# A change to a kernel

A Trainium2 kernel in raw Bass for eight cores. Each change is traced through the code before it is run; then its result is given, and at the end why.

## The inputs

From the reference program:

~~~python
D_MODEL = 1024
BATCH = 1
SEQ = 512
DEPTH = 1
BRANCH_WIDTH = D_MODEL // 2
A_DK = 64
A_DV = 2 * A_DK
A_HEADS = BRANCH_WIDTH // A_DV
A_QK = A_HEADS * 2 * A_DK
B_DK = 64
B_DV = 64
B_HEADS = BRANCH_WIDTH // B_DV
B_GROUPS = 2
B_HPG = B_HEADS // B_GROUPS
CMP_LEN = 32
CMP_STRIDE = 16
SLC_LEN = 64
SLC_TOPK = 16
WIN = 512
PHI_HIDDEN = 256
N_NSA_BRANCH = 3
C_WIDTH = BRANCH_WIDTH
C_WINDOWS = (2, 4, 8, 16)
C_GROUPS = len(C_WINDOWS)
C_GDIM = C_WIDTH // C_GROUPS
N_BRANCH = 3
Q_BLOCK = 128
EPS = 1e-6
NEG_INF = -1e30
BIG = 1e30
SPLIT_SIZES = (A_QK, A_QK, BRANCH_WIDTH, BRANCH_WIDTH,
               B_HEADS * B_DK, N_NSA_BRANCH * 2 * B_GROUPS * B_DK,
               B_HEADS * N_NSA_BRANCH, BRANCH_WIDTH,
               C_WIDTH, C_WIDTH,
               N_BRANCH * D_MODEL)
N_IN = sum(SPLIT_SIZES)
kernel_name = 'hybrid_diff_nsa_pool_block'
_drawn_inputs = setup_inputs
def setup_inputs(seed: int = 0) -> dict:
    key = jax.random.key(seed)
    ks = jax.random.split(key, 20)
    L, D = DEPTH, D_MODEL
    nrm = lambda k, shape, s: jax.random.normal(k, shape, jnp.float32) * s
    return {
        'x': nrm(ks[0], (BATCH, SEQ, D), 1.0),
        'norm_g': 1.0 + nrm(ks[1], (L, D), 0.1),
        'w_in': nrm(ks[2], (L, D, N_IN), D ** -0.5),
        'a_q_g': 1.0 + nrm(ks[3], (L, A_DK), 0.1),
        'a_k_g': 1.0 + nrm(ks[4], (L, A_DK), 0.1),
        'a_lam': nrm(ks[5], (L, 4, A_DK), 0.1),
        'a_subln_g': 1.0 + nrm(ks[6], (L, A_DV), 0.1),
        'b_q_g': 1.0 + nrm(ks[7], (L, B_DK), 0.1),
        'b_k_g': 1.0 + nrm(ks[8], (L, N_NSA_BRANCH, B_DK), 0.1),
        'b_cmp_pos': nrm(ks[9], (L, 2, CMP_LEN, B_DK), 0.1),
        'b_phi_w1': nrm(ks[10], (L, 2, CMP_LEN * B_DK, PHI_HIDDEN), (CMP_LEN * B_DK) ** -0.5),
        'b_phi_w2': nrm(ks[11], (L, 2, PHI_HIDDEN, B_DK), PHI_HIDDEN ** -0.5),
        'c_w': nrm(ks[12], (L, C_GROUPS, C_GDIM, C_GDIM), C_GDIM ** -0.5),
        'c_scale': 1.0 + nrm(ks[13], (L, C_WIDTH), 0.1),
        'w_branch': nrm(ks[14], (L, N_BRANCH, BRANCH_WIDTH, D), BRANCH_WIDTH ** -0.5),
        'w_out': nrm(ks[15], (L, D, D), D ** -0.5),
    }
def setup_inputs(seed=0):
    import zlib
    import numpy as np
    out = dict(_drawn_inputs(seed))
    spreads = {}
    factors = {'a_lam': 17.954, 'b_q_g': 8.0, 'b_k_g': 8.0, 'b_cmp_pos': 6.185, 'a_k_g': 2.889}
    for name, (base, spread) in spreads.items():
        noise = np.random.default_rng([zlib.crc32(name.encode()), seed]).standard_normal(out[name].shape)
        drawn = base * np.exp(spread * noise) if base else spread * noise
        out[name] = __import__('jax').numpy.asarray(drawn.astype(out[name].dtype))
    for name, factor in factors.items():
        out[name] = (out[name] * factor).astype(out[name].dtype)
    return out
~~~

## The kernel

This version passes the check below. Parts that the changes do not touch are left out, as marked.

~~~python
import math
from contextlib import ExitStack
import numpy as np
import concourse.bass as bass
from concourse import mybir
F32, F32R, BF16 = mybir.dt.float32, mybir.dt.float32r, mybir.dt.bfloat16
ALU, ACT, AX = mybir.AluOpType, mybir.ActivationFunctionType, mybir.AxisListType
P = 128
NCORES = 8
EPS, NEG = 1e-6, -1e30
G, HALO = 2, 16
CMP_STRIDE = 16
LAM_INIT = 0.8 - 0.6 * math.exp(-0.3 * 0)
def hybrid_trunk(nc, xT, xoT, xo, gT, qpos, inv_cnt, rows_in, posT, cscaleT, w_in, b_phi_w1, b_phi_w2, c_w,
                 w_branch, w_out, out):
    D, SEQ = xT.shape
    NT, NK = SEQ // P, D // P
    Q = xo.shape[0]
    QH = Q + HALO
    BW = w_branch.shape[1]
    NF = BW // P
    DK = 64
    AH, BH = BW // (2 * DK), BW // DK
    HPG = BH // G
    CP = SEQ // CMP_STRIDE
    NCMP = CP - 1
    CMP_LEN = 2 * CMP_STRIDE
    LP = CMP_LEN // 2
    HID = b_phi_w1.shape[3]
    NH = HID // P
    NG = 3 * BH
    HK = NK // 2
    HALF = HK * BW
    T2_X = 2 * G * SEQ + LP * 2 * G * CP
    N2 = D // BW
    C_AQ, C_AK, C_AV, C_AG, C_BQ = (i * BW for i in range(5))
    C_CMP = 5 * BW
    C_SW = C_CMP + 4 * DK
    C_BBG = C_CMP + 12 * DK
    C_BG = C_BBG + NG
    C_CU, C_CG, C_MG = C_BG + BW, C_BG + 2 * BW, C_BG + 3 * BW
# ... lines 42 to 46 left out
    SCHEDULE = """
# ... lines 48 to 73 left out
    def parse(text):
        return tuple(int(w) if w.isdigit() else w for w in text.split())
    steps = [parse(t) for t in SCHEDULE.split(",")]
    steps = [s if len(s) > 1 else s + (0,) for s in steps]
    CHUNK_COL = {"aq": C_AQ, "ak": C_AK, "av": C_AV, "bq": C_BQ, "ag": C_AG, "bg": C_BG, "cg": C_CG, "sw": C_SW}
    CHUNK_COL.update({f"mg{b}{n}": C_MG + b * D + n * BW for b in range(3) for n in range(N2)})
    def item(name):
        c, _, h = name.partition(".")
# ... lines 82 to 101 left out
    KV_ITEMS = ["sw.0", "sw.1", "av.0", "av.1", "ak.0", "ak.1", "cmp"]
# ... lines 103 to 107 left out
    NKV, NOWN, NX = 2, 7, 4
    def use_step(i, last):
        if i[0] not in KV_ITEMS:
            return steps.index(("own", i[0]))
        if i[0] == "cmp":
            return steps.index(("cmp", last))
        return steps.index(("kv", i[0].split(".")[0], (NT - 1) * last))
    in_order = [s[1] for s in steps if s[0] in ("split", "load")]
    items = [item(n) for n in in_order]
    NAMES = [i[0] for i in items]
    RING = {r: [n for n, i in enumerate(items) if i[4] == r] for r in ("kv", "own")}
# ... lines 119 to 125 left out
    def chunk_of(name):
        return name.split(".")[0]
    chunks = []
# ... lines 129 to 132 left out
    R_CHUNKS = [c for c in chunks if c in CHUNK_COL or c == "bbg"]
# ... lines 134 to 139 left out
    TR_KINDS = ("sums", "ktr", "qtr", "pt", "gtr", "otr", "htr", "phi2", "kctr", "cpt", "mtr")
# ... lines 141 to 144 left out
        elif s[0] in TR_KINDS:
            tr_jobs.append(s)
    def tiles(kind, *names):
        return [(kind, c, t) for c in names for t in range(NT)]
    UNIT_ORDER = list(range(AH, AH + 2 * HPG)) + list(range(AH))
# ... lines 150 to 170 left out
    with ctx:
        def sem(name):
            return ctx.enter_context(nc.semaphore(name))
        def sb(name, shape, dt, c=ctx):
            return c.enter_context(nc.sbuf_tensor(name, shape, dt))
# ... lines 176 to 182 left out
        WT = sb("WT", [P, NT, Q], F32)
        zq, zg = sb("zq", [P, BW], F32), sb("zg", [P, BW], F32)
        kn, sqk = sb("kn", [P, BW], F32), sb("sqk", [P, BW], F32)
        rall = sb("rall", [P, SEQ], F32)
        S = [sb("S0", [P, BW], F32)] + [vB[:, :, :, :].rearrange("p t b n -> p (t b n)")[:, b * BW:(b + 1) * BW] for b in range(2)]
# ... lines 188 to 194 left out
        zb = sb("zb", [Q, NG], F32)
# ... lines 196 to 203 left out
        PT = sb("PT", [P, 2, NT, HPG, P], F32, early)
# ... lines 205 to 212 left out
        acc = sb("acc", [P, BW], F32, late_a)
# ... lines 214 to 226 left out
        X = sb("X", [P, LP, 2, G * CP], F32, early)
# ... lines 228 to 231 left out
        Y = sb("Y", [P, BW], F32, late_h)
        PTc = sb("PTc", [P, HPG, P], F32, late_h)
        xr = sb("xr", [P, BW], F32, late_h)
# ... lines 235 to 238 left out
        PS = ctx.enter_context(nc.psum_tensor("PS", [P, 8, 512], F32))
        B_KV, B_OWN, B_SC, B_TR, B_PVB = 0, 2, 4, 5, 7
        B_PVA = B_KV + kv_tiles.index(("cmp", 0)) % 2
        NROWS = rows_in.shape[0]
# ... lines 243 to 246 left out
        T2f = T2[:, :, :, :].rearrange("p c g s -> p (c g s)")
        zh = T2f[0:G * CP, 0:2 * HID].rearrange("p (c n) -> p c n", c=2)
        HTk = T2f[:, 2 * HID:2 * HID + NH * G * CP].rearrange("p (n r) -> p n r", n=NH)
        o_ = 2 * HID + NH * G * CP
        HTv = T2f[:, o_:o_ + NH * G * P].rearrange("p (n g r b) -> p n g r b", n=NH, g=G, r=HPG)
        o_ += NH * G * P
        Vrep = T2f[:, o_:o_ + P]
        w2 = T2f[:, o_ + 2 * P:o_ + 2 * P + 2 * NH * DK].rearrange("p (c n d) -> p c n d", c=2, n=NH)
        kcn = T2f[0:G * CP, o_ + P:o_ + P + 2 * DK].rearrange("p (a d) -> p a d", a=2)
        rt, ro, rh, r2d = st[:, 0:NT], st[:, NT:NT + 1], st[0:HALO, 66:67], st[:, 67:67 + NT]
        ssk, rk = st[:, 8:24].rearrange("p (a h) -> p a h", a=2), st[:, 24:40].rearrange("p (a h) -> p a h", a=2)
        negmax, rowsum, scl = st[:, 40:42], st[:, 42:44], st[:, 44:46]
# ... lines 259 to 261 left out
        kss, krs = st[:, 64:65], st[:, 65:66]
        raw_in = [sem(f"raw_in{i}") for i in range(NKV)]
        own_in = [sem(f"own_in{i}") for i in range(NOWN)]
        x_in = [sem(f"x_in{i}") for i in range(NX)]
        gcol_in, consts_in, xo_in, inv_in, w2_in, xr_in, stored = (sem(n) for n in (
            "gcol_in", "consts_in", "xo_in", "inv_in", "w2_in", "xr_in", "stored"))
        hi_first, hi_done, lo_pool, lo_dve = sem("hi_first"), sem("hi_done"), sem("lo_pool"), sem("lo_dve")
        used_kv, used_own = sem("used_kv"), sem("used_own")
        pool_consts, dve_consts = sem("pool_consts"), sem("dve_consts")
        hT_hi_done, hT_lo_done, sqx_done, ssum_done = (sem(n) for n in ("hT_hi_done", "hT_lo_done", "sqx_done", "ssum_done"))
        sqo_done, sso_done, mean_done, r_done, rrow_done, ho_done = (sem(n) for n in (
            "sqo_done", "sso_done", "mean_done", "r_done", "rrow_done", "ho_done"))
        diag_done = sem("diag_done")
        kv_made, kn_done, va_done, t2_done = sem("kv_made"), sem("kn_done"), sem("va_done"), sem("t2_done")
        sq_done, ss_done, rk_done = sem("sq_done"), sem("ss_done"), sem("rk_done")
        tr_made, tr_hi, tr_free = sem("tr_made"), sem("tr_hi"), [sem("tr_free0"), sem("tr_free1")]
        own_summed, own_drained, tanh_done, q_normed = sem("own_summed"), sem("own_drained"), sem("tanh_done"), sem("q_normed")
        lam_s, lam_e, gate_t = sem("lam_s"), sem("lam_e"), sem("gate_t")
        scores, maxed, exped, scaled = sem("scores"), sem("maxed"), sem("exped"), sem("scaled")
        top_out, wt_half = sem("top_out"), sem("wt_half")
        wt_done, pv_made, oa_done, ob_done = sem("wt_done"), sem("pv_made"), sem("oa_done"), sem("ob_done")
        o_done, pooled = sem("o_done"), sem("pooled")
        x_pad, x_made = sem("x_pad"), [sem("x_made_dve"), sem("x_made_pool")]
        t2_half, slcwin_made = sem("t2_half"), sem("slcwin_made")
        kc_ss, kc_rs, kc_done = sem("kc_ss"), sem("kc_rs"), sem("kc_done")
        ptc_zero, merged, out_done = sem("ptc_zero"), sem("merged"), sem("out_done")
        dve_link, act_link, pool_link = sem("dve_link"), sem("act_link"), sem("pool_link")
        def slot_of(n):
            ring = items[n][4]
            i = RING[ring].index(n)
            return i, i % (NKV if ring == "kv" else NOWN), (used_kv if ring == "kv" else used_own)
        def view_of(buf, n):
            kt, nc_ = items[n][2:4]
            return buf[:, slot_of(n)[1], 0:kt * nc_].rearrange("p (k n) -> p k n", k=kt)
        def dve_share(size):
            return size // 2
        def wait_used(eng, name):
            i, _, used = slot_of(NAMES.index(name))
            eng.wait_ge(used, i + 1)
        def wait_kv_all_used(eng):
            eng.wait_ge(used_kv, len(KV_ITEMS))
        def wait_loaded(eng, n):
            i, slot, _ = slot_of(n)
            ring, slots = (raw_in, NKV) if items[n][4] == "kv" else (own_in, NOWN)
            eng.wait_ge(ring[slot], 16 * (i // slots + 1))
        HI_DVE = [n for n in RING["kv"] if NAMES[n] in ("sw.0", "sw.1")]
        def wait_hi(eng, n):
            if n in HI_DVE:
                eng.wait_ge(hi_first, HI_DVE.index(n) + 1)
            else:
                eng.wait_ge(hi_done, [m for m in RING["kv"] if m not in HI_DVE].index(n) + 1)
        def wait_split(eng, n):
            eng.wait_ge(lo_pool, slot_of(n)[0] + 1)
            eng.wait_ge(lo_dve, slot_of(n)[0] + 1)
        def last_item(chunk):
            return [n for n in NAMES if chunk_of(n) == chunk][-1]
        def wait_chunk(eng, chunk):
            wait_used(eng, last_item(chunk))
        def own_bank(chunk):
            return PS[:, B_OWN + chunks.index(chunk) % 2, :]
        def own_halves(chunk, ncols):
            b = own_bank(chunk)
            return b[0:Q, 0:ncols], b[Q:2 * Q, 0:ncols]
        def kv_bank(tile):
            return PS[:, B_KV + kv_tiles.index(tile) % 2, :]
        def wait_kv_made(eng, tile):
            eng.wait_ge(kv_made, kv_tiles.index(tile) + 1)
        def wait_kv_drained(eng, n):
            tile = kv_tiles[n]
            if tile in k_tiles:
                eng.wait_ge(kn_done, k_tiles.index(tile) + 1)
            elif tile in v_tiles:
                eng.wait_ge(va_done, v_tiles.index(tile) + 1)
            else:
                eng.wait_ge(t2_done, tile[1] + 1)
        def tr_bank(job):
            return PS[:, B_TR + tr_jobs.index(job) % 2, :]
        def wait_tr_made(eng, job):
            eng.wait_ge(tr_made, tr_jobs.index(job) + 1)
        def free_tr(ins, job):
            ins.then_inc(tr_free[tr_jobs.index(job) % 2], 1)
        def wait_tr_free(eng, job):
            j = tr_jobs.index(job)
            if j >= 2:
                eng.wait_ge(tr_free[j % 2], j // 2)
        def wait_tr_drained(eng, job):
            j = tr_jobs.index(job)
            eng.wait_ge(tr_free[j % 2], j // 2 + 1)
        TRANSPOSED = {"ktd": "ktr", "qtd": "qtr"}
        def hi_jobs(job):
            return [(TRANSPOSED.get(s[0], s[0]),) + s[1:] for s in steps if s[0] in ("ktd", "qtd", "kctr")].index(job)
        def linker(eng, s):
            n = [0]
            def link(ins):
                n[0] += 1
                ins.then_inc(s, 1)
                eng.wait_ge(s, n[0])
            return link
        def sq_no(job):
            return sq_jobs.index(job)
        LAST_A = sc_jobs.index(("sc", AH - 1)) + 1
        GATED = [c for c in chunks if c in ("ag", "bg", "cg", "phi0", "phi1")]
        NORMED = [s[1] for s in steps if s[0] == "qn" or (s[0] == "gate" and s[1] in GATED)]
        DRAINED = [s[1] for s in steps if s[0] == ("gate" if s[1] in GATED else "drain") and s[1] in chunks]
        MGS = [c for c in chunks if c[:2] == "mg"]
        TANHED = [s[1] for s in steps if s[0] == "gate" and (s[1] in GATED or s[1] in MGS)]
        SUMMED = [c for c in chunks if c in ("aq", "bq", "bbg", "ag", "bg", "cg", "phi0", "phi1") or c in MGS]
        def z_of(chunk):
            return {"aq": zq[0:Q, :], "bq": zq[Q:2 * Q, :], "ag": zg[0:Q, :], "bg": zq[0:Q, :], "cg": zg[Q:2 * Q, :]}[chunk]
        def group_pairs(v):
            return v.rearrange("p (a g d) -> p g a d", g=G, d=DK)
        def cu_views(chunk):
            c = int(chunk[2])
            return U4[:, 2 * c:2 * c + 2, :], own_bank(chunk)[:, 0:2 * QH].rearrange("p (g n) -> p g n", g=2)
        def chunk_sum(chunk):
            if chunk in MGS:
                b, n = int(chunk[2]), int(chunk[3])
                t, b_ = own_halves(chunk, BW)
                return S[b][n * Q:(n + 1) * Q, :], t, b_
            if chunk[:2] == "wb":
                t, b_ = own_halves(chunk, BW)
                n = int(chunk[3])
                return (acc, Y, kn)[int(chunk[2])][n * Q:(n + 1) * Q, :], t, b_
            if chunk == "bbg":
                t, b_ = own_halves(chunk, NG)
                return zb[:, :], t, b_
            if chunk[:3] == "phi":
                t, b_ = own_halves(chunk, HID)
                return zh[:, int(chunk[3]), :], t, b_
            t, b_ = own_halves(chunk, BW)
            if chunk in ("bq", "bg"):
                split = [v.rearrange("p (g a d) -> p g a d", g=G, d=DK) for v in (t, b_)]
                return group_pairs(z_of(chunk)), split[0], split[1]
            return z_of(chunk), t, b_
        block = ctx.enter_context(nc.Block())
        @block.sync
        def _(sp):
            def load(n):
                name, view, kt, ncol, ring = items[n]
                i, slot, _ = slot_of(n)
                if ring == "kv":
                    if i >= NKV:
                        wait_split(sp, RING["kv"][i - NKV])
                    sp.dma_start(view_of(raw, n), view).then_inc(raw_in[slot], 16)
                else:
                    if i >= NOWN:
                        sp.wait_ge(used_own, i - NOWN + 1)
                    sp.dma_start(view_of(own, n), view).then_inc(own_in[slot], 16)
            for i in range(NX):
                m = slice(i * NK // NX, (i + 1) * NK // NX)
                sp.dma_start(xall[:, m, :], xT_k[:, m, :]).then_inc(x_in[i], 16)
                if i % 2 == 1:
                    load(i // 2)
            for n in range(2, len(items)):
                if NAMES[n] == "wo0.1":
                    wait_used(sp, "phi1.1")
                    for h in range(N2):
                        sp.dma_start(xr[h * Q:(h + 1) * Q, :], xo[:, h * BW:(h + 1) * BW]).then_inc(xr_in, 16)
                load(n)
            for n in range(N2):
                sp.wait_ge(out_done, n + 1)
                sp.dma_start(out[:, n * BW:(n + 1) * BW], acc[n * Q:(n + 1) * Q, :]).then_inc(stored, 16)
            sp.wait_ge(stored, 16 * N2)
        NCONST = 16 * 4
        def bc(v, shape):
            while len(v.shape) < len(shape):
                v = v.unsqueeze(len(v.shape))
            return v.broadcast_to(shape)
        def blocks_of(eng, c):
            for g in range(G):
                b = T2[:, c, g, :]
                src = bass.AP(b.tensor, b.offset, [list(b.ap[0]), [2, LP], [CMP_STRIDE, NCMP]])
                ins = eng.tensor_tensor(X[:, :, c, g * CP:g * CP + NCMP], src,
                                        bc(pos[:, c * LP:(c + 1) * LP], [P, LP, NCMP]), ALU.add)
            return ins
        @block.gpsimd
        def _(pool):
# ... lines 439 to 450 left out
            pool.sem_inc(pool_consts, 1)
            def power(dst, src, scale, add, p0=0):
                link(pool.tensor_scalar(dst, src, scale, add, ALU.mult, ALU.add))
                return pool.tensor_tensor(dst, dst, half_pow[p0:p0 + dst.shape[0], :].broadcast_to(list(dst.shape)), ALU.pow)
# ... lines 455 to 504 left out
        def _(act):
            link = linker(act, act_link)
            act.dma_start(gcol[:, :], gT).then_inc(gcol_in, 16)
            for step in steps:
                kind, a = step[0], step[1]
                if kind == "x":
                    act.wait_ge(gcol_in, 16)
                    for k in range(a * HK, (a + 1) * HK):
                        if k % (NK // NX) == 0:
                            act.wait_ge(x_in[k * NX // NK], 16)
                        act.activation(hT_hi[:, k, :], xall[:, k, :], ACT.Copy, scale=gcol[:, k:k + 1]).then_inc(hT_hi_done, 1)
                    if a == 0:
                        act.dma_start(xoh[:, :, :], xoT.rearrange("(k p) t -> p k t", p=P)).then_inc(xo_in, 16)
# ... lines 518 to 527 left out
                elif kind == "split" and a not in HI_DVE:
# ... lines 529 to 531 left out
                    if i >= NKV:
                        act.wait_ge(used_kv, i - NKV + 1)
                    act.activation(kv_hi[:, slot, 0:size], raw[:, slot, 0:size], ACT.Copy).then_inc(hi_done, 1)
                elif kind == "sums":
                    act.wait_ge(lam_s, 1)
                    act.activation(lam2, lam2, ACT.Exp).then_inc(lam_e, 1)
                elif kind == "rrow":
                    for i, dst in enumerate((rall[:, :], r_row[:, :])):
                        wait_tr_made(act, ("rrow", i))
                        link(act.activation(dst, tr_bank(("rrow", i))[:, 0:dst.shape[1]], ACT.Copy))
                        act.sem_inc(tr_free[tr_jobs.index(("rrow", i)) % 2], 1)
                    act.sem_inc(rrow_done, 1)
                elif kind == "kd":
                    tile = (a, step[2])
                    wait_kv_made(act, tile)
                    bank = kv_bank(tile)
                    r = rt[:, step[2]:step[2] + 1]
                    if a != "ak":
                        act.wait_ge(r_done, 1)
                    if a == "av":
                        act.activation(vA[:, step[2], :], bank, ACT.Copy, scale=r).then_inc(va_done, 1)
                        continue
                    parts = bank.rearrange("p (b v n) -> p b v n", b=2, v=2)
                    if a == "sw":
                        act.activation(vB[:, step[2], :, :], parts[:, :, 1, :], ACT.Copy, scale=r)
                    j = sq_no(tile)
                    if j >= 1:
                        act.wait_ge(ss_done, j)
                    if a == "ak":
                        act.activation(sqk[:, :], bank, ACT.Square).then_inc(sq_done, 1)
                    else:
                        act.activation(sqk[:, 0:2 * P].rearrange("p (b n) -> p b n", b=2), parts[:, :, 0, :],
                                       ACT.Square).then_inc(sq_done, 1)
                elif kind == "ktd":
                    step = ("ktr",) + step[1:]
                    wait_tr_made(act, step)
                    ks, nb = (KA_hi, AH) if a == "ak" else (KB_hi, 2)
                    t = step[2]
                    if a == "ak":
                        act.wait_ge(slcwin_made, 1)
                    act.activation(ks[:, :, t * P:(t + 1) * P], tr_bank(step)[:, 0:nb * P].rearrange("p (b s) -> p b s", b=nb),
                                   ACT.Copy).then_inc(tr_hi, 1)
                elif kind == "drain":
                    if a[:2] not in ("wo", "cu", "cw"):
                        wait_chunk(act, a)
                        if a == "bg":
                            wait_tr_drained(act, ("qtr", "aq"))
                        dst, top, _ = chunk_sum(a)
                        if a in MGS and a[2] != "0":
                            act.wait_ge(slcwin_made, 1)
                        if a in R_CHUNKS:
                            act.wait_ge(r_done, 1)
                            act.activation(dst, top, ACT.Copy, scale=ro[0:Q, :]).then_inc(top_out, 1)
                        else:
                            act.activation(dst, top, ACT.Copy).then_inc(top_out, 1)
                elif kind == "qs":
                    act.wait_ge(own_summed, SUMMED.index(a) + 1)
                    j = sq_no(step)
                    if j >= 1:
                        act.wait_ge(ss_done, j)
                    p0 = 0 if a == "aq" else Q
                    act.activation(sqk[p0:p0 + Q, :], z_of(a), ACT.Square).then_inc(sq_done, 1)
                elif kind == "gate":
                    if a in GATED:
                        act.wait_ge(own_summed, SUMMED.index(a) + 1)
                        z = chunk_sum(a)[0] if a[:3] == "phi" else z_of(a)
                        act.activation(own_bank(a)[0:Q, 0:z.shape[1]], z, ACT.Tanh, scale=0.5).then_inc(tanh_done, 1)
                    elif a in MGS:
                        act.wait_ge(own_summed, SUMMED.index(a) + 1)
                        z = chunk_sum(a)[0]
                        act.activation(z, z, ACT.Tanh, scale=0.5).then_inc(tanh_done, 1)
                    elif a == "bbg":
                        act.wait_ge(own_summed, SUMMED.index(a) + 1)
                        n = HPG * 3
                        for g in range(G):
                            ins = act.activation(G3[g * Q:(g + 1) * Q, :, :].rearrange("p a j -> p (a j)"),
                                                 zb[:, g * n:(g + 1) * n], ACT.Tanh, scale=0.5)
                        ins.then_inc(gate_t, 1)
                elif kind == "qtd":
# ... lines 611 to 613 left out
                    src = tr_bank(step)[:, 0:4 * Q].rearrange("p (u q) -> p u q", u=4)
                    act.activation(Q_hi[0:Q, u0:u0 + 4, 0:Q], src[0:Q], ACT.Copy)
                    act.activation(Q_hi[Q:2 * Q, u0:u0 + 4, Q:2 * Q], src[Q:2 * Q], ACT.Copy).then_inc(tr_hi, 1)
                elif kind == "mx":
                    act.wait_ge(maxed, sc_jobs.index(("sc", a)) + 1)
# ... lines 619 to 626 left out
                elif kind == "ptd" and units[a][0] == "A":
# ... lines 628 to 631 left out
                    act.activation(WT[:, :, :], tr_bank(step).rearrange("p (k m q) -> p k m q", k=NT, m=2)[:, :, 0, :],
                                   ACT.Copy).then_inc(wt_half, 1)
                elif kind == "ptd":
                    step = ("pt", a)
# ... lines 636 to 666 left out
                elif kind == "cmpd":
                    act.wait_ge(t2_half, a + 1)
                    act.activation(T2[DK:P, a, :, 0:SEQ - 1], T2[0:DK, a, :, 1:SEQ], ACT.Copy).then_inc(t2_done, 1)
                elif kind == "xb":
                    if a == 1:
# ... lines 672 to 700 left out
        def _(dve):
            link = linker(dve, dve_link)
            def low(dst, src, hi):
                return dve.tensor_tensor(dst, src, hi.bitcast(F32), ALU.subtract)
            for step in steps:
# ... lines 706 to 751 left out
                elif kind == "sums":
# ... lines 753 to 758 left out
                    dve.wait_ge(lam_e, 1)
                    link(dve.tensor_scalar(fac[Q:2 * Q, :], lam2[Q:2 * Q, 1:2], lam2[Q:2 * Q, 0:1], -LAM_INIT, ALU.subtract, ALU.add))
                elif kind == "rdiag":
                    dve.wait_ge(r_done, 1)
                    dve.tensor_tensor(diag, ident[:, :].unsqueeze(1).broadcast_to([P, NT, P]), bc(rt, [P, NT, P]), ALU.mult)
                    dve.tensor_scalar(diag_own[0:Q, HALO:QH], ident[0:Q, 0:Q], ro[0:Q, :], None, ALU.mult)
                    link(dve.tensor_scalar(diag_own[0:HALO, 0:HALO], ident[0:HALO, 0:HALO], rh, None, ALU.mult))
                    dve.sem_inc(diag_done, 1)
                elif kind == "ks":
# ... lines 768 to 772 left out
                    dve.reduce_sum(ssk[:, j % 2, 0:nh], sqk[:, 0:nh * DK].rearrange("p (h d) -> p h d", d=DK), AX.X).then_inc(ss_done, 1)
                elif kind == "kn":
                    tile = (a, step[2])
                    j, m = sq_no(tile), k_tiles.index(tile)
                    dve.wait_ge(rk_done, j + 1)
                    if m >= 1:
                        wait_tr_made(dve, ("ktr",) + k_tiles[m - 1])
                    bank = kv_bank(tile)
                    if a == "ak":
                        dve.tensor_tensor(kn[:, :].rearrange("p (h d) -> p h d", d=DK), bank.rearrange("p (h d) -> p h d", d=DK),
                                          bc(rk[:, j % 2, :], [P, BH, DK]), ALU.mult).then_inc(kn_done, 1)
                    else:
                        v = kn[:, 0:2 * P].rearrange("p (b g d) -> p b g d", b=2, d=DK)
                        src = bank.rearrange("p (b v g d) -> p b v g d", b=2, v=2, d=DK)
                        for b in range(2):
                            ins = dve.tensor_tensor(v[:, b], src[:, b, 0], bc(rk[:, j % 2, b * G:(b + 1) * G], [P, G, DK]), ALU.mult)
                        link(ins)
                        dve.tensor_tensor(v, v, kgain[:, 1:3, :].unsqueeze(2).broadcast_to([P, 2, G, DK]), ALU.mult).then_inc(kn_done, 1)
                elif kind == "ktd":
                    step = ("ktr",) + step[1:]
                    dve.wait_ge(tr_hi, hi_jobs(step) + 1)
                    hi, lo, nb = (KA_hi, KA_lo, AH) if a == "ak" else (KB_hi, KB_lo, 2)
                    sl = slice(step[2] * P, (step[2] + 1) * P)
                    free_tr(low(lo[:, :, sl], tr_bank(step)[:, 0:nb * P].rearrange("p (b s) -> p b s", b=nb), hi[:, :, sl]), step)
                elif kind == "drain":
                    if a[:2] not in ("wo", "cu", "cw"):
                        dve.wait_ge(top_out, [c for c in chunks if c[:2] not in ("wo", "cu", "cw")].index(a) + 1)
                        dst, _, bot = chunk_sum(a)
                    if a in SUMMED:
                        if a in R_CHUNKS:
                            for d, b in ([(dst[:, g], bot[:, g]) for g in range(G)] if a in ("bq", "bg") else [(dst, bot)]):
                                ins = dve.scalar_tensor_tensor(d, b, ro[Q:2 * Q, :], d, ALU.mult, ALU.add)
                            ins.then_inc(own_summed, 1)
                        else:
                            dve.tensor_tensor(dst, bot, dst, ALU.add).then_inc(own_summed, 1)
                        dve.wait_ge(own_summed, SUMMED.index(a) + 1)
                        if a not in GATED:
                            dve.sem_inc(own_drained, 1)
                    elif a[:2] == "cu":
                        u, src = cu_views(a)
                        wait_chunk(dve, a)
                        dve.wait_ge(scores, LAST_A)
                        dve.wait_ge(rrow_done, 1)
                        link(dve.tensor_tensor(u, src, r_row[:, :].unsqueeze(1).broadcast_to([P, 2, QH]), ALU.mult))
                        dve.sem_inc(own_drained, 1)
                    elif a == "cw":
                        wait_chunk(dve, a)
                        wait_tr_drained(dve, ("gtr", "cg"))
                        src = own_bank(a)[:, 0:NF * Q].rearrange("p (g t) -> p g t", g=NF)
                        link(dve.tensor_tensor(oCf[:, :, :], src, gCT[:, :, :], ALU.mult))
                        dve.sem_inc(own_drained, 1)
                        dve.sem_inc(o_done, 1)
                    elif a[:2] == "wb":
                        link(dve.tensor_tensor(dst, bot, dst, ALU.add))
                        dve.sem_inc(own_drained, 1)
                    else:
                        n = int(a[2])
                        rows_ = slice(n * Q, (n + 1) * Q)
                        wait_chunk(dve, a)
                        top, bot = own_halves(a, BW)
                        dve.wait_ge(xr_in, 16 * N2)
                        link(dve.tensor_tensor(acc[rows_, :], top, xr[rows_, :], ALU.add))
                        dve.tensor_tensor(acc[rows_, :], bot, acc[rows_, :], ALU.add).then_inc(out_done, 1)
                elif kind == "qs":
                    j = sq_no(step)
                    p0 = 0 if a == "aq" else Q
                    dve.wait_ge(sq_done, j + 1)
                    dve.wait_ge(rk_done, j - 1)
                    dve.reduce_sum(ssk[p0:p0 + Q, j % 2, :], sqk[p0:p0 + Q, :].rearrange("p (h d) -> p h d", d=DK),
                                   AX.X).then_inc(ss_done, 1)
                elif kind == "gate":
                    if a in GATED:
                        z = chunk_sum(a)[0] if a[:3] == "phi" else z_of(a)
                        dve.wait_ge(tanh_done, TANHED.index(a) + 1)
                        link(dve.scalar_tensor_tensor(z, own_bank(a)[0:Q, 0:z.shape[1]], 1.0, z, ALU.add, ALU.mult))
                        dve.sem_inc(own_drained, 1)
                        dve.sem_inc(q_normed, 1)
                elif kind == "qn":
                    j = sq_no(("qs", a))
                    p0 = 0 if a == "aq" else Q
                    z = z_of(a).rearrange("p (h d) -> p h d", d=DK)
                    dve.wait_ge(rk_done, j + 1)
                    link(dve.tensor_tensor(z, z, bc(rk[p0:p0 + Q, j % 2, :], [Q, BH, DK]), ALU.mult))
                    if a == "aq":
                        link(dve.tensor_tensor(z, z, again[0:Q, :].unsqueeze(1).broadcast_to([Q, BH, DK]), ALU.mult))
                    dve.sem_inc(q_normed, 1)
                elif kind == "qtd":
                    step = ("qtr",) + step[1:]
# ... lines 861 to 865 left out
                elif kind == "gates":
                    v = G3[:, :, :].rearrange("p a j -> p (a j)")
                    dve.wait_ge(gate_t, 1)
                    link(dve.tensor_scalar(v, v, 1.0, 0.5, ALU.add, ALU.mult))
                    link(dve.tensor_tensor(G3[:, :, 0], G3[:, :, 0], hascmp.broadcast_to([P, HPG]), ALU.mult))
                elif kind == "mx":
# ... lines 872 to 882 left out
                elif kind == "ptd" and units[a][0] == "A":
                    step = ("pt", a)
                    dve.wait_ge(wt_half, a + 1)
                    src = tr_bank(step).rearrange("p (k m q) -> p k m q", k=NT, m=2)
                    link(dve.tensor_tensor(WT[:, :, :], WT[:, :, :], src[:, :, 1, :], ALU.add))
# ... lines 888 to 953 left out
                elif kind == "ob":
                    dve.wait_ge(pv_made, AH + 1)
                    wait_tr_drained(dve, ("gtr", "bg"))
                    o = PS[:, B_PVB, :].rearrange("p (a g q) -> p a g q", a=HPG, g=G)
                    for g in range(G):
# ... lines 959 to 962 left out
                elif kind in ("merge", "merge1"):
# ... lines 964 to 966 left out
                    for n in ns:
                        dve.wait_ge(tanh_done, TANHED.index(f"mg{b}{n}") + 1)
                    link(dve.scalar_tensor_tensor(y, S[b][rows_, :], 1.0, y, ALU.add, ALU.mult))
                    if b:
# ... lines 971 to 973 left out
        def _(pe):
            pe.wait_ge(pool_consts, 1)
            def stationary(name, k):
                c = chunk_of(name)
                half = int(name.split(".")[1]) if "." in name else 0
                if c[:3] == "phi":
                    return X[:, half * LP // 2 + k, int(c[3]), :]
                if c[:2] == "wb":
                    return oT[int(c[2])][:, k, :]
                if c[:2] == "wo":
                    return mT[:, half * HK + k, :]
                return ho[:, half * HK + k, HALO:QH]
            def own_piece(name):
                n, c = NAMES.index(name), chunk_of(name)
                w = view_of(own, n)
                kt, ncol = items[n][2:4]
                first, last = name in (c, f"{c}.0"), name == last_item(c)
                bank = own_bank(c)
                wait_loaded(pe, n)
                if first:
                    if chunks.index(c) >= 2:
                        pe.wait_ge(own_drained, DRAINED.index(chunks[chunks.index(c) - 2]) + 1)
                    if c[:2] == "wb":
                        if c[2] == "0":
                            wait_tr_drained(pe, ("otr", 0))
# ... lines 999 to 1002 left out
                    elif c[:3] == "phi":
                        pe.wait_ge(x_pad, 1)
                        pe.wait_ge(x_made[int(c[3])], 1)
                    elif c == "cw":
                        pe.wait_ge(pooled, 1)
                    elif c[:2] != "wo":
                        pe.wait_ge(ho_done, 1)
                if c[:2] == "wo":
                    wait_tr_drained(pe, ("mtr", int(name.split(".")[1])))
                if c[:2] == "cu":
                    for g in range(2):
                        for k in range(kt):
                            ins = pe.matmul(bank[:, g * QH:(g + 1) * QH], w[:, k, g * P:(g + 1) * P], ho[:, k, :],
                                            start=k == 0, stop=k == kt - 1)
                elif c == "cw":
                    for g in range(NF):
                        ins = pe.matmul(bank[:, g * Q:(g + 1) * Q], w[:, g, :], L2[:, g, 0:Q], start=True, stop=True)
                else:
                    for k in range(kt):
                        o = bank[0:Q, 0:ncol] if k % 2 == 0 else bank[Q:2 * Q, 0:ncol]
                        ins = pe.matmul(o, stationary(name, k), w[:, k, :], start=first and k < 2, stop=last and k >= kt - 2)
                ins.then_inc(used_own, 1)
            def three(o, s, m, start, stop):
                pe.matmul(o, s[0], m[0], start=start, stop=False)
                pe.matmul(o, s[0], m[1], start=False, stop=False)
                return pe.matmul(o, s[1], m[0], start=False, stop=stop)
            def transposes(step, views, idn):
                wait_tr_free(pe, step)
                n = views[0].shape[0]
                for i, v in enumerate(views):
                    ins = pe.transpose(tr_bank(step)[0:v.shape[1], i * n:(i + 1) * n], v, idn)
                ins.then_inc(tr_made, 1)
            def blocks(z, n):
                return [z[:, i * P:(i + 1) * P] for i in range(n)]
            def value_a(h):
                pe.wait_ge(wt_done, h + 1)
                pe.wait_ge(va_done, NT)
                pe.wait_ge(t2_half, 1)
                for kt in range(NT):
                    ins = pe.matmul(PS[0:Q, B_PVA, h * P:(h + 1) * P], WT[:, kt, :], vA[:, kt, h * P:(h + 1) * P],
                                    start=kt == 0, stop=kt == NT - 1)
                ins.then_inc(pv_made, 1)
            id0, id1 = ident[0:Q, 0:Q], ident[Q:2 * Q, Q:2 * Q]
            for step in steps:
# ... lines 1047 to 1049 left out
                elif kind == "sums":
                    bank = tr_bank(step)
                    pe.wait_ge(sso_done, 1)
                    pe.matmul(bank[:, 2 * NT:2 * NT + 2], sso[:, 0:2 * Q], ones[:, 0:2], start=True, stop=True)
                    pe.matmul(bank[0:HALO, 2 * NT + 2:2 * NT + 4], sso[:, 2 * Q:2 * Q + HALO], ones[:, 0:2], start=True, stop=True)
                    pe.wait_ge(ssum_done, 1)
                    for t in range(NT):
                        ins = pe.matmul(bank[:, 2 * t:2 * t + 2], rall[:, t * P:(t + 1) * P], ones[:, 0:2], start=True, stop=True)
                    ins.then_inc(tr_made, 1)
                elif kind == "rrow":
# ... lines 1060 to 1102 left out
                elif kind == "qtr":
                    pe.wait_ge(q_normed, NORMED.index(a) + 1)
                    transposes(step, blocks(z_of(a), 4), id0 if a == "aq" else id1)
                elif kind == "gtr":
                    pe.wait_ge(q_normed, NORMED.index(a) + 1)
                    transposes(step, blocks(z_of(a), 4), id0 if a == "bg" else id1)
                elif kind == "sc":
# ... lines 1110 to 1113 left out
                    wait_tr_drained(pe, ("ktr", "ak" if u == "A" else "sw", NT - 1))
                    wait_tr_drained(pe, ("qtr", "aq" if u == "A" else "bq"))
                    pe.wait_ge(dve_consts, 1)
                    k = [v[:, uk if u == "A" else uk - AH, :] for v in ((KA_hi, KA_lo) if u == "A" else (KB_hi, KB_lo))]
# ... lines 1118 to 1150 left out
                elif kind == "htr":
                    pe.wait_ge(q_normed, NORMED.index("phi1") + 1)
                    transposes(step, [zh[:, c, n * P:(n + 1) * P] for c in range(2) for n in range(NH)], ident[0:G * CP, 0:G * CP])
                elif kind == "phi2":
# ... lines 1155 to 1171 left out
def rows_of(a_q_g, a_k_g, b_q_g, b_k_g, a_subln_g, a_lam):
    return np.ascontiguousarray(np.concatenate([v.reshape(-1) for v in (a_q_g, a_k_g, b_q_g, b_k_g, a_subln_g, a_lam)]))
def kernel(x, norm_g, w_in, a_q_g, a_k_g, a_lam, a_subln_g, b_q_g, b_k_g, b_cmp_pos, b_phi_w1, b_phi_w2, c_w, c_scale,
           w_branch, w_out):
    from concourse.bass_utils import run_bass_kernel_spmd
    S, D = x.shape[1:]
# ... lines 1178 to 1204 left out
    args = [nc.dram_tensor(n, list(maps[0][n].shape), F32, kind="ExternalInput").ap() for n in names]
    args.append(nc.dram_tensor("out", [q, D], F32, kind="ExternalOutput").ap())
# ... lines 1207 to 1210 left out
~~~

## The check

Each version is built for the chip and then run in the instruction-level simulator with its race detector on. The run must end, and the outputs must be finite and agree with the reference within bounds. A version can fail by a data race, a semaphore race, a deadlock, NaN or inf, wrong values, a read of memory that it has not written, or a refusal by the build. The simulator fills memory that was never written with NaN and refuses most reads of bytes that still belong to an earlier tile.

## Change 1, to the kernel above

~~~diff
--- before.py
+++ after.py
@@ -275,10 +275,10 @@
         kv_made, kn_done, va_done, t2_done = sem("kv_made"), sem("kn_done"), sem("va_done"), sem("t2_done")
         sq_done, ss_done, rk_done = sem("sq_done"), sem("ss_done"), sem("rk_done")
         tr_made, tr_hi, tr_free = sem("tr_made"), sem("tr_hi"), [sem("tr_free0"), sem("tr_free1")]
-        own_summed, own_drained, tanh_done, q_normed = sem("own_summed"), sem("own_drained"), sem("tanh_done"), sem("q_normed")
+        wb_out, own_summed, own_drained, tanh_done, q_normed = sem("wb_out"), sem("own_summed"), sem("own_drained"), sem("tanh_done"), sem("q_normed")
         lam_s, lam_e, gate_t = sem("lam_s"), sem("lam_e"), sem("gate_t")
         scores, maxed, exped, scaled = sem("scores"), sem("maxed"), sem("exped"), sem("scaled")
-        top_out, wt_half = sem("top_out"), sem("wt_half")
+        wt_half = sem("wt_half")
         wt_done, pv_made, oa_done, ob_done = sem("wt_done"), sem("pv_made"), sem("oa_done"), sem("ob_done")
         o_done, pooled = sem("o_done"), sem("pooled")
         x_pad, x_made = sem("x_pad"), [sem("x_made_dve"), sem("x_made_pool")]
@@ -319,9 +319,8 @@
             wait_used(eng, last_item(chunk))
         def own_bank(chunk):
             return PS[:, B_OWN + chunks.index(chunk) % 2, :]
-        def own_halves(chunk, ncols):
-            b = own_bank(chunk)
-            return b[0:Q, 0:ncols], b[Q:2 * Q, 0:ncols]
+        def own_top(chunk, ncols):
+            return own_bank(chunk)[0:Q, 0:ncols]
         def kv_bank(tile):
             return PS[:, B_KV + kv_tiles.index(tile) % 2, :]
         def wait_kv_made(eng, tile):
@@ -376,23 +375,22 @@
         def chunk_sum(chunk):
             if chunk in MGS:
                 b, n = int(chunk[2]), int(chunk[3])
-                t, b_ = own_halves(chunk, BW)
-                return S[b][n * Q:(n + 1) * Q, :], t, b_
+                t = own_top(chunk, BW)
+                return S[b][n * Q:(n + 1) * Q, :], t
             if chunk[:2] == "wb":
-                t, b_ = own_halves(chunk, BW)
+                t = own_top(chunk, BW)
                 n = int(chunk[3])
-                return (acc, Y, kn)[int(chunk[2])][n * Q:(n + 1) * Q, :], t, b_
+                return (acc, Y, kn)[int(chunk[2])][n * Q:(n + 1) * Q, :], t
             if chunk == "bbg":
-                t, b_ = own_halves(chunk, NG)
-                return zb[:, :], t, b_
+                t = own_top(chunk, NG)
+                return zb[:, :], t
             if chunk[:3] == "phi":
-                t, b_ = own_halves(chunk, HID)
-                return zh[:, int(chunk[3]), :], t, b_
-            t, b_ = own_halves(chunk, BW)
+                t = own_top(chunk, HID)
+                return zh[:, int(chunk[3]), :], t
+            t = own_top(chunk, BW)
             if chunk in ("bq", "bg"):
-                split = [v.rearrange("p (g a d) -> p g a d", g=G, d=DK) for v in (t, b_)]
-                return group_pairs(z_of(chunk)), split[0], split[1]
-            return z_of(chunk), t, b_
+                return group_pairs(z_of(chunk)), t.rearrange("p (g a d) -> p g a d", g=G, d=DK)
+            return z_of(chunk), t
         block = ctx.enter_context(nc.Block())
         @block.sync
         def _(sp):
@@ -576,14 +574,21 @@
                         wait_chunk(act, a)
                         if a == "bg":
                             wait_tr_drained(act, ("qtr", "aq"))
-                        dst, top, _ = chunk_sum(a)
+                        dst, top = chunk_sum(a)
                         if a in MGS and a[2] != "0":
                             act.wait_ge(slcwin_made, 1)
                         if a in R_CHUNKS:
                             act.wait_ge(r_done, 1)
-                            act.activation(dst, top, ACT.Copy, scale=ro[0:Q, :]).then_inc(top_out, 1)
+                            for d, t_ in ([(dst[:, g], top[:, g]) for g in range(G)] if a in ("bq", "bg") else [(dst, top)]):
+                                ins = act.activation(d, t_, ACT.Copy, scale=ro[0:Q, :])
                         else:
-                            act.activation(dst, top, ACT.Copy).then_inc(top_out, 1)
+                            ins = act.activation(dst, top, ACT.Copy)
+                        if a in SUMMED:
+                            ins.then_inc(own_summed, 1)
+                            act.wait_ge(own_summed, SUMMED.index(a) + 1)
+                        else:
+                            link(ins)
+                            act.sem_inc(wb_out, 1)
                 elif kind == "qs":
                     act.wait_ge(own_summed, SUMMED.index(a) + 1)
                     j = sq_no(step)
@@ -795,19 +800,11 @@
                     sl = slice(step[2] * P, (step[2] + 1) * P)
                     free_tr(low(lo[:, :, sl], tr_bank(step)[:, 0:nb * P].rearrange("p (b s) -> p b s", b=nb), hi[:, :, sl]), step)
                 elif kind == "drain":
-                    if a[:2] not in ("wo", "cu", "cw"):
-                        dve.wait_ge(top_out, [c for c in chunks if c[:2] not in ("wo", "cu", "cw")].index(a) + 1)
-                        dst, _, bot = chunk_sum(a)
-                    if a in SUMMED:
-                        if a in R_CHUNKS:
-                            for d, b in ([(dst[:, g], bot[:, g]) for g in range(G)] if a in ("bq", "bg") else [(dst, bot)]):
-                                ins = dve.scalar_tensor_tensor(d, b, ro[Q:2 * Q, :], d, ALU.mult, ALU.add)
-                            ins.then_inc(own_summed, 1)
-                        else:
-                            dve.tensor_tensor(dst, bot, dst, ALU.add).then_inc(own_summed, 1)
+                    if a in SUMMED and a not in GATED:
                         dve.wait_ge(own_summed, SUMMED.index(a) + 1)
-                        if a not in GATED:
-                            dve.sem_inc(own_drained, 1)
+                        dve.sem_inc(own_drained, 1)
+                    elif a in GATED:
+                        pass
                     elif a[:2] == "cu":
                         u, src = cu_views(a)
                         wait_chunk(dve, a)
@@ -823,16 +820,14 @@
                         dve.sem_inc(own_drained, 1)
                         dve.sem_inc(o_done, 1)
                     elif a[:2] == "wb":
-                        link(dve.tensor_tensor(dst, bot, dst, ALU.add))
+                        dve.wait_ge(wb_out, [c for c in chunks if c[:2] == "wb"].index(a) + 1)
                         dve.sem_inc(own_drained, 1)
                     else:
                         n = int(a[2])
                         rows_ = slice(n * Q, (n + 1) * Q)
                         wait_chunk(dve, a)
-                        top, bot = own_halves(a, BW)
                         dve.wait_ge(xr_in, 16 * N2)
-                        link(dve.tensor_tensor(acc[rows_, :], top, xr[rows_, :], ALU.add))
-                        dve.tensor_tensor(acc[rows_, :], bot, acc[rows_, :], ALU.add).then_inc(out_done, 1)
+                        dve.tensor_tensor(acc[rows_, :], own_bank(a)[0:Q, 0:BW], xr[rows_, :], ALU.add).then_inc(out_done, 1)
                 elif kind == "qs":
                     j = sq_no(step)
                     p0 = 0 if a == "aq" else Q
@@ -1019,8 +1014,7 @@
                         ins = pe.matmul(bank[:, g * Q:(g + 1) * Q], w[:, g, :], L2[:, g, 0:Q], start=True, stop=True)
                 else:
                     for k in range(kt):
-                        o = bank[0:Q, 0:ncol] if k % 2 == 0 else bank[Q:2 * Q, 0:ncol]
-                        ins = pe.matmul(o, stationary(name, k), w[:, k, :], start=first and k < 2, stop=last and k >= kt - 2)
+                        ins = pe.matmul(bank[0:Q, 0:ncol], stationary(name, k), w[:, k, :], start=first and k == 0, stop=last and k == kt - 1)
                 ins.then_inc(used_own, 1)
             def three(o, s, m, start, stop):
                 pe.matmul(o, s[0], m[0], start=start, stop=False)
~~~

### Trace

1. Hunks in order.
 - Semaphores: `top_out` goes and `wb_out` comes, so the count is unchanged.
 - `own_halves` becomes `own_top`, which is rows 0:Q of the chunk's bank.
 - `chunk_sum` returns two values instead of three.
 - ACT `drain` writes the whole sum to dst. `own_summed` is incremented by ACT, and `wb_out` after a link for wb chunks.
 - DVE `drain` no longer adds. It waits on `own_summed` or `wb_out` and increments `own_drained`; gated chunks do nothing.
 - DVE `wo` drain becomes one add from bank rows 0:Q and `xr`.
 - PE: all k go to `bank[0:Q, 0:ncol]`, with start at `first and k == 0` and stop at `last and k == kt - 1`.

2. Numbers. SEQ is 512 over eight cores, so Q = 64. BW = 512 and NK = 8. CP = 32, so G*CP = 64 = Q. The own banks are 2 and 3, chosen by `chunks.index(chunk) % 2`. The output is 64 partitions by at most 512 fp32, which is one bank.

3. Does the accumulation group stay right? Take `aq.0`, whose kt appears to be HK = 4 (`item` is partly left out).
 - k=0 has start true, which clears the bits of the bank on quadrants 0 and 1 and overwrites.
 - k=1 formerly had start true on rows 64:128. It now has start false on rows 0:64 and adds.
 - k=2 and k=3 add. In `aq.1`, `first` is false, so k=0..3 all add, and k=3 stops.
 
 A one-piece chunk has `first` and `last` both true, so it starts at 0 and ends at kt-1. Every k writes the same columns, so no column is left without a start. MATMULs complete in program order, so `ins.then_inc(used_own, 1)` on the last one covers the group.

4. Are there stale bits or data in the bank? Tanh values that ACT put into rows 0:Q of a gated chunk remain there, but the next chunk's start overwrites all columns it uses. Rows 64:128 are not read by any 64-row drain. `cu` uses all 128 rows with its own starts for both g. Within it, g=1's start comes after g=0's group has finished, so no open group is broken.

5. Are all readers of the lower half gone? ACT drain, DVE gate and the `wo` drain read `[0:Q]`, and ACT gate writes `[0:Q]`. DVE drain no longer names `bot`. `chunk_sum(a)[0]` in the gates still gives dst from a pair. `dst, top = chunk_sum(a)` matches two returned values in every branch, including bq/bg, where both views have shape [64, G, HPG, 64].

6. ACT for bq. `dst[:, g]` is [64, 4, 64] and so is `top[:, g]`, from "(g a d)" against "(a g d)". g=0 sends columns 0:256 to the even 64-column blocks and g=1 the rest to the odd ones, which is the old permutation. The engine queue is strict FIFO, and the increment sits on the second activation. `wait_ge(own_summed, ...)` follows before anything later on ACT. The scale is `ro[0:Q, :]`, a [64,1] pointer in SBUF. Its bytes are covered by `act.wait_ge(r_done, 1)`, as for the former top half.

7. Who increments `own_summed` now? Only ACT, one per SUMMED chunk. The first is worth 1, a middle one index+1, the last len(SUMMED). ACT waits on each value after issuing it, so increments come in order. DVE once incremented in the same step order, so the indices fit. `wb_out` counts 1, 2, ... in chunk order from ACT alone, after the link's wait, and the DVE index is over the same wb list.

8. For a non-gated chunk such as aq, DVE waits on `own_summed` and then does `sem_inc(own_drained, 1)`. The wait shows that ACT's read of the bank is complete, so PE may start chunk+2 in it. Previously the DVE's own add also had to finish, but that add no longer touches the bank. `own_drained` remains DVE-only.

9. For a gated chunk such as ag, does DVE see z without the removed wait? ACT writes z, waits `own_summed`, and then runs Tanh from z to the bank with `tanh_done`. DVE waits `tanh_done`, then reads the bank and z and writes z through `link`, then increments `own_drained`. Completion of Tanh implies completion of z's write. The PSUM bank is touched by PE, ACT, ACT, DVE in strict succession, so there is no collision.

10. Normed chunks: ACT Square waits on `own_summed`, DVE reduces after `sq_done`, and `qn` waits for `rk_done`. Its read of z therefore follows the ACT write by that chain, although the pool lines between are left out. For mg chunks, ACT waits, applies tanh in place, and `merge` waits for `tanh_done`. For bbg, `zb` is written, waited for and read by ACT, then `gate_t` goes to DVE.

11. Did the old `own_summed` hold ACT back behind DVE somewhere that matters now?
 - `sqk` reuse has its own `act.wait_ge(ss_done, j)`.
 - bg over `zq[0:Q]` has `wait_tr_drained(act, ("qtr", "aq"))`.
 - S[1] and S[2] over vB have `slcwin_made`.
 - zh over T2 follows PE's phi matmul, which waited on `x_made`. Columns 0:512 lie in c=0, g=0, whose source DVE or Pool has already read. ACT wrote this dst first before the change as well.
 - G3 has no earlier DVE writer in the printed lines.
 - acc, Y and kn were first written by ACT under the same `wait_chunk`.
 
 The destination ranges are unchanged, so the early/late aliases meet no new address.

12. Did DVE's old wait on its own add order something else on DVE? That wait also let earlier DVE instructions finish. The printed users carry their own: `link` in qn, gate, cu, cw and merge, the wait on `sq_done` in ks, and the waits on `rk_done` and `tr_made` in kn. Parts of DVE are left out (888 to 953 and others) and are not judged.

13. wb chunks: ACT copies PSUM to acc, Y or kn and links, then `wb_out`. DVE waits, increments `own_drained`, and later merges with y as input. The write precedes by `wb_out`. For n=1 the destination is rows 64:128 from PSUM rows 0:64, a shift the old top copy also made, and start partition 64 is a quadrant start.

14. `wo` drain: `wait_chunk` covers all eight matmuls over the two pieces. One input is in PSUM and one is `xr` in SBUF, so there is at most one PSUM tensor and no pair of SBUF inputs in different quadrants. `xr` arrives by `xr_in` 32. acc's former content was read by PE's mtr transposes, which precede the last piece of each wo chunk on PE. `out_done` rides on the sole add, and sync waits n+1 before the store. The sum is top plus residual, which equals the old top+bot+residual.

15. Can it deadlock? ACT's drain depends on PE, `r_done`, `slcwin_made` and a transpose drain, all waited on before. DVE waits on fewer things. ACT waits on itself only after issuing. No new edge points from ACT to a later DVE step.

16. Weighing. The arithmetic is a regrouping in fp32. The riskiest new access is DVE's gate read of z, now written wholly by ACT with the drain wait removed. It is closed by `dve.wait_ge(tanh_done, TANHED.index(a) + 1)` behind ACT's own `own_summed` wait. What remains is a left-out line that leaned on DVE's completed add, which would show as a race. The forecast is a pass.

Verdict before the run: it passes the check (chance of passing: 87 in 100).

### Result

The version passed the check. It also gave the right result on a Trainium2 chip.

## Why change 1 passed

A near version failed with a semaphore race:

~~~text
SemaphoreRace: DVE (I-1035) increments semaphore 152:own_drained from 17 to 18 and is not ordered after PE (I-2024)'s wait for it >= 17, which can be met by Activation (I-615) (incremented it to 17) and also by this update: on hardware the wait may pass after either.
~~~

From that version to this one:

~~~diff
--- before.py
+++ after.py
@@ -590,6 +590,4 @@
                             link(ins)
                             act.sem_inc(wb_out, 1)
-                        if a not in GATED:
-                            act.sem_inc(own_drained, 1)
                 elif kind == "qs":
                     act.wait_ge(own_summed, SUMMED.index(a) + 1)
@@ -803,5 +801,8 @@
                     free_tr(low(lo[:, :, sl], tr_bank(step)[:, 0:nb * P].rearrange("p (b s) -> p b s", b=nb), hi[:, :, sl]), step)
                 elif kind == "drain":
-                    if a in SUMMED:
+                    if a in SUMMED and a not in GATED:
+                        dve.wait_ge(own_summed, SUMMED.index(a) + 1)
+                        dve.sem_inc(own_drained, 1)
+                    elif a in GATED:
                         pass
                     elif a[:2] == "cu":
@@ -821,4 +822,5 @@
                     elif a[:2] == "wb":
                         dve.wait_ge(wb_out, [c for c in chunks if c[:2] == "wb"].index(a) + 1)
+                        dve.sem_inc(own_drained, 1)
                     else:
                         n = int(a[2])
~~~

The easiest place to break is who increments `own_drained`, the semaphore PE waits on before it reuses banks 2 and 3. ACT now does the draining, so it could seem natural for ACT to signal too. The near version did so: after each non-gated drain ACT ran `act.sem_inc(own_drained, 1)`, while DVE still incremented the same semaphore for gated chunks, `cu` and `cw`. The message shows PE's wait for >= 17 could be met by Activation's I-615 or by DVE's I-1035, which takes it from 17 to 18 and is not ordered after that wait. A plain count that either engine's unordered increment can meet cannot tell PE which bank was freed.

In this version DVE does `dve.wait_ge(own_summed, SUMMED.index(a) + 1)` and then `dve.sem_inc(own_drained, 1)`. For wb chunks it waits on `wb_out` and then increments. Every printed increment of `own_drained` is now on one queue in step order, so value n means the first n entries of `DRAINED`. The rule comes from the message. `own_summed` and `wb_out` each have ACT as their only printed incrementer.

The values hold because one group of matmuls starts at `first and k == 0` and then adds (PSUM page). DVE's gate sees z through `tanh_done`, which ACT raises after its own `own_summed` wait. The chip run also gave the right result.

The trace in hindsight. Steps 7 and 8 decided it: "`own_drained` remains DVE-only", with the semaphores that ACT alone raises. Step 9 closed the removed DVE wait.

Step 11 holds in "Columns 0:512 lie in c=0, g=0". `zh` is `T2f[0:G * CP, 0:2 * HID]`; with HID = 256 its columns are 0:512, which is right, and with SEQ = 512 they are c=0, g=0.

Step 3's kt and step 10's pool part rested on left-out lines, and step 12 left DVE's unseen parts unjudged. The pass settles for the simulator the doubt of step 16 about a left-out line leaning on DVE's add. The chip's right result does not exclude such a race there.

To carry over. When draining moves from one engine to another, check that each semaphore waited on by count is still incremented by one engine, or that its increments are otherwise ordered, and that, where the order a removed wait gave is still needed, another wait or an explicit drain gives it.
